# A change to a kernel

A Trainium2 kernel in raw Bass. Each change is traced through the code before it is run; then its result is given, and at the end why.

## The inputs

From the reference program:

~~~python
D_MODEL = 1024
BATCH = 1
SEQ = 1024
DEPTH = 2
DEC_BATCH = 8
DEC_SEQ = 1
PAST_LEN = 2048
PAGE_SIZE = 128
N_MIXERS = 2
N_ATTN_LAYERS = (DEPTH + 1) // 2
N_CONV_LAYERS = DEPTH // 2
N_HEADS = 16
HEAD_DIM = D_MODEL // N_HEADS
CONV_WIDTH = 3
D_FF = -(-8 * D_MODEL // (3 * 256)) * 256
Q_BLOCK = 128
RMS_EPS = 1e-6
FORGET_BIAS_INIT = 3.0
NEG_INF = -1e30
kernel_name = "fox_shortconv_hybrid_step"
_drawn_inputs = setup_inputs
def setup_inputs(seed: int = 0) -> dict:
    key = jax.random.key(seed)
    ks = jax.random.split(key, 24)
    n_pages = PAST_LEN // PAGE_SIZE
    n_used = DEC_BATCH * n_pages
    n_pool = n_used + (n_used + 3) // 4
    f32 = jnp.float32
    nrm = lambda k, shape, scale: jax.random.normal(k, shape, f32) * scale
    page_table = jax.random.permutation(ks[6], n_pool)[:n_used].reshape(DEC_BATCH, n_pages).astype(jnp.int32)
    return {
        "x_prompt": nrm(ks[0], (BATCH, SEQ, D_MODEL), 1.0),
        "x_sample": nrm(ks[1], (DEC_BATCH, DEC_SEQ, D_MODEL), 1.0),
        "cache_k": nrm(ks[2], (N_ATTN_LAYERS, n_pool, PAGE_SIZE, N_HEADS, HEAD_DIM), 1.0),
        "cache_v": nrm(ks[3], (N_ATTN_LAYERS, n_pool, PAGE_SIZE, N_HEADS, HEAD_DIM), 1.0),
        "cache_logf": jax.nn.log_sigmoid(FORGET_BIAS_INIT + nrm(ks[4], (N_ATTN_LAYERS, n_pool, PAGE_SIZE, N_HEADS), 1.0)),
        "state_conv": nrm(ks[5], (N_CONV_LAYERS, DEC_BATCH, CONV_WIDTH - 1, D_MODEL), 1.0),
        "page_table": page_table,
        "norm_mix": 1.0 + nrm(ks[7], (DEPTH, D_MODEL), 0.02),
        "norm_ffn": 1.0 + nrm(ks[8], (DEPTH, D_MODEL), 0.02),
        "w_ffn_in": nrm(ks[9], (DEPTH, D_MODEL, 2 * D_FF), D_MODEL ** -0.5),
        "w_ffn_out": nrm(ks[10], (DEPTH, D_FF, D_MODEL), D_FF ** -0.5),
        "norm_final": 1.0 + nrm(ks[11], (D_MODEL,), 0.02),
        "attn_w_qkvf": nrm(ks[12], (N_ATTN_LAYERS, D_MODEL, 3 * D_MODEL + N_HEADS), D_MODEL ** -0.5),
        "attn_b_f": FORGET_BIAS_INIT + nrm(ks[13], (N_ATTN_LAYERS, N_HEADS), 0.1),
        "attn_w_o": nrm(ks[14], (N_ATTN_LAYERS, D_MODEL, D_MODEL), D_MODEL ** -0.5),
        "conv_w_in": nrm(ks[15], (N_CONV_LAYERS, D_MODEL, 3 * D_MODEL), D_MODEL ** -0.5),
        "conv_kernel": nrm(ks[16], (N_CONV_LAYERS, CONV_WIDTH, D_MODEL), CONV_WIDTH ** -0.5),
        "conv_w_out": nrm(ks[17], (N_CONV_LAYERS, D_MODEL, D_MODEL), D_MODEL ** -0.5),
    }
def setup_inputs(seed=0):
    import zlib
    import numpy as np
    out = dict(_drawn_inputs(seed))
    spreads = {}
    factors = {}
    for name, (base, spread) in spreads.items():
        noise = np.random.default_rng([zlib.crc32(name.encode()), seed]).standard_normal(out[name].shape)
        drawn = base * np.exp(spread * noise) if base else spread * noise
        out[name] = __import__('jax').numpy.asarray(drawn.astype(out[name].dtype))
    for name, factor in factors.items():
        out[name] = (out[name] * factor).astype(out[name].dtype)
    return out
~~~

## The kernel

This version passes the check below. Parts that the changes do not touch are left out, as marked.

~~~python
from contextlib import ExitStack, contextmanager
import concourse.bass as bass
from concourse import mybir
F32 = mybir.dt.float32
F32R = mybir.dt.float32r
BF16 = mybir.dt.bfloat16
I32 = mybir.dt.int32
ALU = mybir.AluOpType
ACT = mybir.ActivationFunctionType
X_AXIS = mybir.AxisListType.X
P = 128
NEG_INF = -1e30
RMS_EPS = 1e-6
class Count:
    def __init__(self, semaphore, step=1):
        self.sem, self.step, self.value, self.ups = semaphore, step, 0, 0
    def up(self):
        self.value = self.value + self.step
        self.ups += 1
        return self.value
# ... lines 21 to 37 left out
):
    _, S, D = x_prompt.shape
    NSEQ = x_sample.shape[0]
    _, POOL, PAGE, H, DH = cache_k.shape
    NPG = page_table.shape[1]
    DFF = w_ffn_out.shape[1]
    T = S + NSEQ
    KT = D // P
# ... lines 46 to 48 left out
    BANK = 512
    NPAIR = H // 2
    QS = DH ** -0.5
    NPAGES = NSEQ * NPG
    KSLOT, VSLOT = 4, 2
# ... lines 54 to 60 left out
    v_pages = cache_v.rearrange("l g p h d -> (l g) p (h d)")
# ... lines 62 to 70 left out
    x_spill = nc.dram_tensor("x_spill", [KT, P, T], F32, kind="Internal").ap()
    o_spill = nc.dram_tensor("o_spill", [KT, P, S], F32, kind="Internal").ap()
    q_spill = nc.dram_tensor("q_spill", [NSEQ, D], F32, kind="Internal").ap()
    def w_tile(w, row, kts, col):
        return w[row:row + kts * P, bass.ds(col, P)].rearrange("(k p) c -> p k c", p=P)
    ctx = ExitStack()
    with ctx:
        def sb(name, shape, dt, stack=ctx):
            return stack.enter_context(nc.sbuf_tensor(name, shape, dt))
        def sem(name):
            return ctx.enter_context(nc.semaphore(name))
        PS = ctx.enter_context(nc.psum_tensor("PS", [P, 8 * BANK], F32))
        def group(s):
            return PS[:, 3 * s * BANK:3 * (s + 1) * BANK].rearrange("p (b n) -> p b n", b=NB)[:, :, 0:TB]
        def bank(n, a=0, b=BANK):
            return PS[:, n * BANK + a:n * BANK + b]
        def blocks(ap):
            return ap.rearrange("p (b n) -> p b n", b=NB)
        RS_TAIL = 5 * BANK + 400
# ... lines 90 to 92 left out
        a_hi = sb("a_hi", [P, KT, T], F32R)
        a_lo = sb("a_lo", [P, KT, T], F32R)
# ... lines 95 to 97 left out
        rinv = sb("rinv", [P, T], F32)
# ... lines 99 to 101 left out
        o_smp = sb("o_smp", [P, KT, NSEQ], F32)
        eps = sb("eps", [P, 1], F32)
        att = ExitStack()
        s_bias = sb("s_bias", [P, H, NPAGES], F32, att)
        s_new = sb("s_new", [P, NSEQ, H], F32, att)
        negcum = sb("negcum", [P, S], F32R, att)
# ... lines 108 to 111 left out
        zeros = sb("zeros", [P, P], F32, att)
        pages_sb = sb("pages_sb", [1, NPAGES], I32, att)
        with ExitStack() as front:
# ... lines 115 to 121 stand in the diff
            small = sb("small", [P, 8], F32, front)
            bf_col = sb("bf_col", [H, 1], F32, front)
            wseg = [sb(f"wseg{s}", [P, KT, 256], F32, front) for s in range(2)]
            q_s = sb("q_s", [NSEQ, D], F32, front)
            k_s = sb("k_s", [NSEQ, D], F32, front)
            lt = sb("lt", [P, (TT + 1) * H], F32, front)
            page_col = sb("page_col", [P, 1], I32, front)
            suffix = sb("suffix", [P, P], F32, front)
            owner = sb("owner", [NSEQ, P], F32, front)
            tot = sb("tot", [P, H], F32, front)
            snew_row = sb("snew_row", [NSEQ, H], F32, front)
            negd = sb("negd", [NSEQ, NSEQ], F32, front)
            mask_f = sb("mask_f", [P, P], F32, front)
        with ExitStack() as front2:
            lf = sb("lf", [P, PAGE * H], F32, front2)
            lc = sb("lc", [P, PAGE * H], F32, front2)
            gz = sb("gz", [H, T], F32, front2)
            ge = sb("ge", [H, T], F32, front2)
            gw = sb("gw", [H, T], F32, front2)
            gd = sb("gd", [H, T], F32, front2)
        with ExitStack() as loop:
            q_hi = sb("q_hi", [P, S], F32R, loop)
            q_lo = sb("q_lo", [P, S], F32R, loop)
            k_hi = sb("k_hi", [P, S], F32R, loop)
            k_lo = sb("k_lo", [P, S], F32R, loop)
            qv_raw = sb("qv_raw", [P, T], F32, loop)
            k_raw = sb("k_raw", [P, T], F32, loop)
# ... lines 149 to 151 left out
            probs = [sb(f"probs{n}", [P, S], F32, loop) for n in range(4)]
            pt_hi = [sb(f"pt_hi{n}", [P, BANK], F32R, loop) for n in range(2)]
            pt_lo = [sb(f"pt_lo{n}", [P, BANK], F32R, loop) for n in range(2)]
            sel = [sb(f"sel{h}", [P, P], F32R, loop) for h in range(2)]
            kpage = sb("kpage", [P, KSLOT, D], F32, loop)
            vpage = sb("vpage", [P, VSLOT, D], F32, loop)
            q_bc = sb("q_bc", [P, D], F32, loop)
            o_pair = sb("o_pair", [P, S], F32, loop)
# ... lines 160 to 162 left out
            s_raw = sb("s_raw", [P, NPG, H], F32, loop)
            z = sb("z", [P, NPG + 1, H], F32, loop)
            ps = sb("ps", [P, NPG + 1, H], F32, loop)
# ... lines 166 to 172 left out
        x_res = sb("x_res", [P, KT, T], F32)
        b_hi = sb("b_hi", [P, KT, T], F32R)
        b_lo = sb("b_lo", [P, KT, T], F32R)
        t0 = sb("t0", [P, T], F32)
        t1 = sb("t1", [P, T], F32)
        t2 = sb("t2", [P, T + 2], F32)
        t3 = sb("t3", [P, T], F32)
# ... lines 180 to 193 left out
        misc_in = sem("misc_in")
        lf_in = sem("lf_in")
        vec_t = sem("vec_t")
# ... lines 197 to 203 stand in the diff
        sqa = sem("sqa")
        rs = sem("rs")
        rq = sem("rq")
# ... lines 207 to 240 left out
        pvd = sem("pvd")
        ocp = sem("ocp")
        oad = sem("oad")
# ... lines 244 to 249 stand in the diff
        vfr = sem("vfr")
        sa1 = sem("sa1")
        sa2 = sem("sa2")
# ... lines 253 to 255 left out
        sa6 = sem("sa6")
        sa7 = sem("sa7")
        sa8 = sem("sa8")
# ... lines 259 to 265 stand in the diff
        xin = sem("xin")
        sil = sem("sil")
        prd = sem("prd")
# ... lines 269 to 275 left out
        NORMS = dict(mix0=0, mix1=1, ffn0=2, ffn1=3, final=4)
        TAP = 5
        PREV = 8
        steps16 = [(h, t) for h in range(2) for t in range(TT)]
        POOL_K = (1, 2, 4, 5, 6, 7, 8, 9, 10, 11, 12, 13, 14, 15)
# ... lines 281 to 300 stand in the diff
            wl = [Count(w_lod[s]) for s in range(2)]
            def load_w(s, src, kts=KT, cols=P, first=False):
                if not first:
                    sp.wait_ge(w_lod[s], wl[s].up())
                sp.dma_start(raw[s][:, 0:kts, 0:cols], src).then_inc(w_raw[s], 16)
            load_w(0, w_qkvf[:, 3 * D:3 * D + H].rearrange("(k p) c -> p k c", p=P), cols=H, first=True)
            load_w(1, w_tile(w_qkvf, 0, KT, D), first=True)
            NSEG = 3 * D // 256
            for n in range(NSEG):
# ... lines 310 to 316 stand in the diff
                sp.dma_start(wseg[n % 2][:, :, :],
                             w_qkvf[:, n * 256:(n + 1) * 256].rearrange("(k p) c -> p k c", p=P)).then_inc(wsg[n % 2], 16)
            sp.wait_ge(sme, NSEG)
# ... lines 320 to 324 left out
                         lt[:, 0:TT * H].rearrange("p (t h) -> p t h", h=H)).then_inc(out0, 16)
            sp.dma_start(logf_sample.rearrange("l b o h -> (l b o) h"),
                         lt[0:NSEQ, TT * H:(TT + 1) * H]).then_inc(out0, 16)
# ... lines 328 to 335 stand in the diff
                return sp.value_load(pages_sb[0:1, bass.ds(n, 1)], min_val=0, max_val=POOL - 1)
            def load_k(i, g, fresh):
                if not fresh:
                    sp.wait_ge(kfr, kf.up())
                src = k_pages[bass.ds(page_id(i * NPG + g), 1), :, :].rearrange("a p n -> p (a n)")
                sp.dma_start(kpage[:, g % KSLOT, :], src).then_inc(kin[g % KSLOT], 16)
            def load_v(b, g, fresh):
                if not fresh:
                    sp.wait_ge(vfr, vf.up())
                src = v_pages[bass.ds(page_id(b * NPG + g), 1), :, :].rearrange("a p n -> p (a n)")
                sp.dma_start(vpage[:, g % VSLOT, :], src).then_inc(vin[g % VSLOT], 16)
            def pair(i, first=False, v_fresh=False, last=False):
# ... lines 348 to 350 left out
                if not first:
                    sp.wait_ge(kfr, kf.value + KSLOT)
                    sp.dma_start(q_bc[:, :], q_spill[bass.ds(i, 1), :].to_broadcast([P, D])).then_inc(qbi, 16)
                for g in range(KEYS_IN_PROJECTION):
                    load_k(i, g, first and g < KSLOT)
                    if g == 3 and not first:
                        load_v(i - 1, 0, v_fresh)
                        load_v(i - 1, 1, v_fresh)
                for n in range(16):
                    if n % 2 == 0 and n // 2 < NPG - KEYS_IN_PROJECTION:
                        load_k(i, KEYS_IN_PROJECTION + n // 2, False)
                    if n >= 2 and not first:
                        load_v(i - 1, n, False)
# ... lines 364 to 366 left out
                        load_w(0, w_tile(w_o, 0, KT, 0) if last else w_tile(w_qkvf, 0, KT, i * P + P))
            pair(0, first=True)
            pair(1, v_fresh=True)
# ... lines 370 to 385 stand in the diff
                    load_w(0, w_tile(w, row, kts, i * (2 * P)), kts)
                    load_w(1, w_tile(w, row, kts, i * (2 * P) + P), kts)
            def ffn_loads(l):
# ... lines 389 to 410 left out
        def _(gp):
# ... lines 412 to 426 left out
            then(gp.affine_select(out=suffix[:, :], in_=suffix[:, :], compare_op=ALU.is_ge, fill=0.0, base=NPG - 1,
                                  pattern=[[NPG, NSEQ], [0, NPG]], channel_multiplier=-1))
            then(gp.affine_select(out=owner[:, :], in_=ones[0:NSEQ, :], compare_op=ALU.is_ge, fill=0.0, base=0,
                                  pattern=[[1, P]], channel_multiplier=-NPG))
            gp.affine_select(out=owner[:, :], in_=owner[:, :], compare_op=ALU.is_ge, fill=0.0, base=NPG - 1,
                             pattern=[[-1, P]], channel_multiplier=NPG).then_inc(cst, 1)
# ... lines 433 to 447 left out
            def low(s, kts=KT, cols=P):
                gp.wait_ge(w_hid[s], wh[s].up())
                gp.tensor_tensor(w_lo[s][:, 0:kts, 0:cols], raw[s][:, 0:kts, 0:cols],
                                 w_hi[s][:, 0:kts, 0:cols].bitcast(F32), ALU.subtract).then_inc(w_lod[s], 1)
            sums = Count(sqa)
            def add_squares(total, tile, first=False):
                gp.wait_ge(sqr, sq.up())
# ... lines 455 to 465 left out
            gp.wait_ge(ftr, KT)
            gp.wait_ge(vec_t, 1)
            gp.indirect_dma_start(out=lf[:, :], out_offset=None, in_=logf_pages,
                                  in_offset=bass.IndirectOffsetOnAxis(ap=page_col[:, 0:1], axis=0)).then_inc(lf_in, 16)
# ... lines 470 to 473 left out
            def multiply(g):
                kp[g % KSLOT].up()
                if g in POOL_K:
                    gp.wait_ge(kin[g % KSLOT], kp[g % KSLOT].value)
                    gp.tensor_tensor(kpage[:, g % KSLOT, :], kpage[:, g % KSLOT, :], q_bc[:, :], ALU.mult)\
# ... lines 479 to 493 left out
            with counted_loop(gp, 1, NPAIR, {qb: 1, wh[0]: 2, wh[1]: 1,
                                             **{kp[n]: 4 for n in range(KSLOT)}}) as i:
                pair(False)
            z3 = t2[:, 0:T]
            rsc = Count(rs)
            def out_lows(last=False, final=False):
                def turn(more=True):
                    for s in range(2):
                        if more:
                            low(s)
                        if final:
                            add_squares(z3, t3[:, :])
# ... lines 506 to 515 left out
            hi_c = Count(bhi)
            def ffn_lows(last):
                for c, n in enumerate(CHUNKS):
                    with counted_loop(gp, 0, n, {wh[0]: 1, wh[1]: 1, hi_c: 1}) as j:
                        low(0)
                        low(1)
                        gp.wait_ge(bhi, hi_c.up())
                        gp.tensor_tensor(b_lo[:, bass.ds(j, 1), :].rearrange("p a t -> p (a t)"), t1[:, :],
                                         b_hi[:, bass.ds(j, 1), :].rearrange("p a t -> p (a t)").bitcast(F32),
                                         ALU.subtract).then_inc(blo, 1)
                    end = c == len(CHUNKS) - 1
                    out_lows(last=last and end, final=end)
# ... lines 528 to 533 stand in the diff
                for r in range(6):
                    low(r % 2)
            hi_c.value = hi_c.value + KT
            gp.wait_ge(blo, hi_c.value)
# ... lines 538 to 540 left out
        def _(act):
# ... lines 542 to 548 left out
            def high(s, cols=P, fresh=False):
# ... lines 550 to 552 left out
                act.activation(w_hi[s][:, :, 0:cols], raw[s][:, :, 0:cols], ACT.Copy).then_inc(w_hid[s], 1)
            act.wait_ge(x_in, 16)
            act.wait_ge(cst, 7)
            then(act.activation(sqt[0][0:NSEQ, 0:D], xsmp[:, :], ACT.Square, accum_out=small[0:NSEQ, 0:1]))
            act.activation(small[0:NSEQ, 1:2], small[0:NSEQ, 0:1], ACT.Sqrt, bias=eps[0:NSEQ, :],
                           scale=1.0 / D).then_inc(rsm, 1)
            sa, fe, rd = ctr(sqa, fev, rs)
            def normed(m, x, norm, square_to):
                act.activation(a_hi[:, m, :] if isinstance(m, int) else
                               a_hi[:, bass.ds(m, 1), :].rearrange("p a t -> p (a t)"),
                               x, ACT.Copy, scale=vecs[:, m, NORMS[norm]:NORMS[norm] + 1] if isinstance(m, int) else
                               vecs[:, bass.ds(m, 1), NORMS[norm]:NORMS[norm] + 1].rearrange("p a o -> p (a o)"))\
                   .then_inc(ahi, 1)
                squares(x, square_to)
            def squares_free():
                act.wait_ge(sqa, sa.value)
            def squares(x, square_to):
                act.activation(square_to, x, ACT.Square).then_inc(sqr, 1)
                sa.up()
            def roots():
                act.wait_ge(rs, rd.up())
                act.activation(rinv[:, S:T], PS[:, RS_TAIL:RS_TAIL + NSEQ], ACT.Sqrt, bias=eps[:, :],
                               scale=1.0 / D).then_inc(rq, 1)
                act.activation(rinv[:, 0:S], PS[:, 6 * BANK:8 * BANK], ACT.Sqrt, bias=eps[:, :],
                               scale=1.0 / D).then_inc(rq, 1)
            act.wait_ge(vec_d, 1)
            for m in range(KT):
# ... lines 580 to 586 stand in the diff
            roots()
            high(0)
            act.wait_ge(fz, 1)
# ... lines 590 to 599 left out
            def pair(i, first=False, sample=True):
                high(0)
                act.wait_ge(ev[0], evc[0].up())
                act.activation(q_hi[:, :], qv_raw[:, 0:S], ACT.Copy).then_inc(qkv_h, 1)
                act.wait_ge(ev[1], evc[1].up())
                act.activation(k_hi[:, :], k_raw[:, 0:S], ACT.Copy).then_inc(qkv_h, 1)
# ... lines 606 to 611 left out
                for n in range(2):
                    act.wait_ge(tkt, tk.up())
                    act.activation(k_tok[:, 4 * n:4 * n + 4, :], bank(4 + n).rearrange("p (t c) -> p t c", c=P),
                                   ACT.Copy).then_inc(tke, 1)
                    then_count()
                act.wait_ge(tke, tkv.value)
                act.dma_start(k_out[:, :, bass.ds(i * P, P)], k_tok[:, :, :]).then_inc(ktd, 16)
                slot = [0]
                def exponentials(n, t):
# ... lines 621 to 625 left out
                    act.activation(probs[(n % 2) * 2 + t % 2][:, 0:w],
                                   PS[:, 2 * (t % 2) * BANK:2 * (t % 2) * BANK + w], ACT.Exp,
                                   bias=nmax[:, k:k + 1], accum_out=lsum[:, k:k + 1]).then_inc(exd, 1)
                def v_rows():
                    if not first:
                        act.wait_ge(vtd, vd.up())
                    for n in range(2):
                        act.wait_ge(tkt, tk.up())
                        act.activation(v_tok[:, 4 * n:4 * n + 4, :], bank(4 + n).rearrange("p (t c) -> p t c", c=P), ACT.Copy)
# ... lines 635 to 641 left out
                    act.dma_start(v_out[:, :, bass.ds(i * P, P)], v_tok[:, :, :]).then_inc(vtd, 16)
                def high_transposed(g, n):
# ... lines 644 to 646 left out
                    act.activation(pt_hi[slot[0] % 2][:, :], bank(4 + slot[0] % 2), ACT.Copy).then_inc(pth, 1)
                    slot[0] += 1
                def output_half(n):
# ... lines 650 to 656 left out
                    act.activation(o_tmp[h * DH:(h + 1) * DH, :], PS[rows[0]:rows[1], 6 * BANK:6 * BANK + 256],
                                   ACT.Copy).then_inc(ocp, 1)
# ... lines 659 to 677 left out
                act.dma_start(o_spill[bass.ds(i, 1), :, :].rearrange("a p t -> p (a t)"), o_pair[:, :]).then_inc(osp, 16)
# ... lines 679 to 683 left out
            with counted_loop(act, 1, NPAIR, {wr[0]: 2, wr[1]: 1, done[0]: 2, done[1]: 1, evc[0]: 2, evc[1]: 1, tk: 4, tkv: 4,
                                              mx: 16, ptc: 20, pv: 20, oac: 8, kd: 1, vd: 1, s5: 1,
                                              opd: 20}) as i:
                pair(i)
            act.wait_ge(sa5, s5.up())
            act.activation(ps[:, :, :], z[:, :, :], ACT.Exp).then_inc(sa6, 1)
# ... lines 690 to 696 stand in the diff
                def turn(i, more=True):
                    for s in range(2):
                        if more:
                            high(s)
                        if norm:
# ... lines 702 to 704 left out
                            if norm == "final":
                                squares(x, t3[:, :])
                            else:
                                normed(2 * i + s, x, norm, t3[:, :])
# ... lines 709 to 720 left out
            def ffn_highs(norm):
                for c, n in enumerate(CHUNKS):
                    with counted_loop(act, 0, n, {wr[0]: 1, wr[1]: 1, done[0]: 1, done[1]: 1, evc[0]: 1, evc[1]: 1,
# ... lines 724 to 726 left out
                        act.activation(t0[:, :], t0[:, :], ACT.Silu).then_inc(sil, 1)
# ... lines 728 to 730 left out
                        act.activation(tile(b_hi, j), t1[:, :], ACT.Copy).then_inc(bhi, 1)
# ... lines 732 to 735 left out
            with counted_loop(act, 0, KT // 2, {wr[0]: 3, wr[1]: 3, done[0]: 3, done[1]: 3, evc[0]: 3, evc[1]: 3,
                                                pr: 2}) as i:
                for r in range(6):
                    high(r % 2)
                    evc[r % 2].up()
                    if r % 3 == 2:
                        act.wait_ge(prd, pr.up())
                        act.activation(tile(b_hi, 2 * i + r // 3), t3[:, :], ACT.Copy).then_inc(bhi, 1)
            for n in range(2):
                act.wait_ge(cvp, 1)
                act.activation(t0[0:2 + NSEQ, n * BANK:(n + 1) * BANK], PS[0:2 + NSEQ, (6 + n) * BANK:(7 + n) * BANK],
                               ACT.Copy).then_inc(cvc, 1)
            act.wait_ge(cvc, 2)
            act.dma_start(conv_prompt.rearrange("l o j d -> (l o j) d"), t0[0:2, 0:D]).then_inc(outs, 16)
            act.dma_start(conv_sample[0, :, 1, :], t0[2:2 + NSEQ, 0:D]).then_inc(outs, 16)
# ... lines 751 to 764 left out
        def _(pe):
# ... lines 766 to 792 left out
            for k in range(KT):
# ... lines 794 to 796 left out
                if k >= 2:
                    pe.wait_ge(fev, k - 1)
# ... lines 799 to 801 left out
                pe.transpose(PS[:, base + S:base + T], xsmp[:, k * P:(k + 1) * P], ident[0:NSEQ, 0:NSEQ])\
                  .then_inc(ftr, 1)
# ... lines 804 to 813 left out
            pe.wait_ge(fev, KT)
# ... lines 815 to 817 left out
            def gate_rows():
# ... lines 819 to 821 left out
                pe.transpose(PS[0:NSEQ, 3 * BANK + TT * H:3 * BANK + (TT + 1) * H], gz[:, S:T], ident[0:H, 0:H])\
# ... lines 823 to 831 left out
            for n in range(3 * D // 256):
# ... lines 833 to 835 left out
                for k in range(KT):
                    ins = pe.matmul(PS[0:NSEQ, (6 + n % 2) * BANK:(6 + n % 2) * BANK + 256], hs[:, k, :],
# ... lines 838 to 853 left out
            vi = [Count(vin[n], 16) for n in range(VSLOT)]
            so = Count(so1)
            def sample_max():
                pe.wait_ge(sa1, s1.up())
                pe.transpose(PS[0:H, 7 * BANK + S_MAX:7 * BANK + S_MAX + P], zmax[:, :], ident[:, :]).then_inc(sa2, 1)
# ... lines 859 to 862 left out
            def quadrant(j, a, b):
                return PS[32 * j:32 * j + HQ, 7 * BANK + a:7 * BANK + b]
            def sample_sum():
                pe.wait_ge(sa7, s7.up())
                for j in range(4):
                    ins = pe.matmul(quadrant(j, S_SUM, S_SUM + 1), psum_s[:, HQ * j:HQ * (j + 1)], ones[:, 0:1],
                                    start=True, stop=True)
# ... lines 870 to 878 stand in the diff
                    pe.matmul(quadrant(j, S_OUT, S_OUT + 256), ps[0:NSEQ, NPG, HQ * j:HQ * (j + 1)],
                              v_s[:, 256 * j:256 * (j + 1)], start=False, stop=True)
            def sample_turn():
# ... lines 882 to 888 left out
            def scores(h, t):
                base = 2 * (t % 2) * BANK
                r = rows(h)
                width = max(256, P * (t + 1))
                spans = [(0, min(BANK, width))] + ([(BANK, max(BANK + 256, width))] if width > BANK else [])
                q = slice(t * P, (t + 1) * P)
                for a, b in spans:
                    out = PS[:, base + a:base + b]
# ... lines 897 to 901 left out
                    if diagonal:
                        ins = pe.matmul(PS[:, base + t * P:base + (t + 1) * P], ident_b[:, :], mask_b[:, :],
                                        start=False, stop=True)
                ins.then_inc(sd, 1)
            def transpose_group(n, g, slot):
                for k in range(2):
                    for t in range(2):
                        future = g == n % 4 and k > t
                        src = zeros[:, :] if future else probs[(n % 2) * 2 + t][:, (2 * g + k) * P:(2 * g + k + 1) * P]
                        ins = pe.transpose(bank(4 + slot % 2, (2 * k + t) * P, (2 * k + t + 1) * P), src, ident[:, :])
                ins.then_inc(ptd, 1)
            def value_group(h, jj, g, slot, new=False):
# ... lines 914 to 916 left out
                for k in range(2):
                    kt = 2 * g + k
                    v = v_pack[:, kt, h, :, :].rearrange("p a d -> p (a d)")
                    pe.matmul(PS[:, 6 * BANK:6 * BANK + 256], v, pt_hi[slot % 2][:, 256 * k:256 * (k + 1)],
                              start=kt == 0, stop=False)
                    ins = pe.matmul(PS[:, 6 * BANK:6 * BANK + 256], v, pt_lo[slot % 2][:, 256 * k:256 * (k + 1)],
                                    start=False, stop=kt == 2 * jj + 1)
                ins.then_inc(pvd, 1)
            def transposes(src, n):
                for t in range(4):
                    ins = pe.transpose(bank(4 + n, t * P, (t + 1) * P), src[:, (4 * n + t) * P:(4 * n + t + 1) * P],
                                       ident[:, :])
                ins.then_inc(tkt, 1)
            def pair(first=False, sample=True, last=False):
# ... lines 931 to 954 left out
                slot = 0
                for n in range(9):
# ... lines 957 to 966 left out
                    if n < 8:
                        score(0)
                        if n > 0 and sample:
                            value_page(2 * n)
                    elif sample:
                        value_new()
                        sample_sum()
                    if n > 0:
# ... lines 975 to 980 left out
                        for g in range(min(2, jj + 1)):
                            transpose_group(n - 1, g, slot + g)
                    if n < 8:
                        score(1)
                    elif not last:
# ... lines 986 to 991 left out
                    if n > 0:
                        for g in range(jj + 1):
                            if n == 8 and not last:
                                product_steps(0, a_hi, a_lo, range(2 * g, 2 * g + 2))
                            value_group(h, jj, g, slot + g, first and n == 1)
                            if g + 2 <= jj:
                                transpose_group(n - 1, g + 2, slot + g + 2)
                            if g == 0 and n < 8 and sample:
                                value_page(2 * n + 1)
                        slot += jj + 1
# ... lines 1002 to 1006 left out
            with counted_loop(pe, 1, NPAIR - 1, {
                    s1: 1, s3: 1, s6: 1, s7: 1, so: 1, ql: 2, tl: 2, te: 4, ex: 16, pn: 16, pl: 20, oa: 8, se: 1,
                    wlo[0]: 2, wlo[1]: 1, evd[0]: 2, evd[1]: 1, **{vi[n]: 8 for n in range(VSLOT)}}) as i:
                pair()
            pair(last=True)
            sample_max()
# ... lines 1013 to 1019 stand in the diff
            bl = Count(blo)
            def out_product(kts):
                product(0, b_hi, b_lo, kts, parts=bl)
                product(1, b_hi, b_lo, kts)
                with counted_loop(pe, 1, KT // 2, {wlo[0]: 1, wlo[1]: 1, evd[0]: 1, evd[1]: 1}) as i:
                    product(0, b_hi, b_lo, kts)
                    product(1, b_hi, b_lo, kts)
            def next_norm():
                pe.wait_ge(ev[1], evd[1].value + 1)
                sum_squares(t2)
# ... lines 1030 to 1056 left out
            for m in range(KT):
                ins = pe.transpose(PS[0:2 + NSEQ, 6 * BANK + m * P:6 * BANK + (m + 1) * P], conv_rows[:, m, :], ident[:, :])
# ... lines 1059 to 1064 left out
            for m in range(KT):
# ... lines 1066 to 1069 left out
                base = 3 * s * BANK
                for t in range(TT):
                    pe.transpose(PS[:, base + t * P:base + (t + 1) * P], x_res[:, m, t * P:(t + 1) * P], ident[:, :])
                pe.transpose(PS[0:NSEQ, base + 2 * BANK:base + 2 * BANK + P], x_res[:, m, S:T], ident[:, :])\
                  .then_inc(ytt, 1)
        @block.vector
        def _(dve):
# ... lines 1077 to 1082 left out
            def low_normed(m, x, norm):
                dve.wait_ge(ahi, ah.up())
                if isinstance(m, int):
                    out, hi, g = a_lo[:, m, :], a_hi[:, m, :], vecs[:, m, NORMS[norm]:NORMS[norm] + 1]
                else:
                    out = a_lo[:, bass.ds(m, 1), :].rearrange("p a t -> p (a t)")
                    hi = a_hi[:, bass.ds(m, 1), :].rearrange("p a t -> p (a t)")
                    g = vecs[:, bass.ds(m, 1), NORMS[norm]:NORMS[norm] + 1].rearrange("p a o -> p (a o)")
                dve.scalar_tensor_tensor(out=out, in0=x, scalar=g, in1=hi.bitcast(F32), op0=ALU.mult,
                                         op1=ALU.subtract).then_inc(alo, 1)
# ... lines 1093 to 1103 left out
            dve.tensor_copy(vecs[:, :, :].rearrange("p k r -> p (k r)"), PS[:, 6 * BANK:6 * BANK + 24 * KT])\
               .then_inc(vec_d, 1)
            dve.tensor_copy(ident_b[:, :], ident[:, :])
            dve.tensor_copy(mask_b[:, :], mask_f[:, :])
            dve.wait_ge(rsm, 1)
# ... lines 1109 to 1124 stand in the diff
            reciprocals()
            def segment(n):
                dve.wait_ge(smm, n + 1)
                dst = (q_s, k_s, v_s)[n // 4]
                dve.tensor_scalar(dst[:, n % 4 * 256:(n % 4 + 1) * 256],
                                  PS[0:NSEQ, (6 + n % 2) * BANK:(6 + n % 2) * BANK + 256], small[0:NSEQ, 2:3],
# ... lines 1131 to 1145 left out
            then(dve.tensor_scalar(gw[:, :], gw[:, :], 1.0, None, ALU.subtract))
            then(dve.tensor_scalar(sqt[0][0:H, :], gw[:, :], 0.0, None, ALU.is_equal))
            then(dve.tensor_tensor(gw[:, :], gw[:, :], sqt[0][0:H, :], ALU.add))
# ... lines 1149 to 1154 left out
            then(dve.tensor_tensor(ge[:, :], ge[:, :], sqt[0][0:H, :], ALU.mult))
            segment(6)
            then(dve.tensor_tensor(gw[:, :], gw[:, :], ge[:, :], ALU.add))
            dve.scalar_tensor_tensor(out=gz[:, :], in0=gz[:, :], scalar=0.0, in1=gw[:, :], op0=ALU.min,
                                     op1=ALU.subtract).then_inc(lgt_in, 1)
            dve.wait_ge(lgt_in, 1)
            segment(7)
            then(dve.memset(sqt[0][:, :], 1.0))
            then(dve.tensor_tensor_scan(ge[:, 0:S], sqt[0][0:H, 0:S], gz[:, 0:S], 0.0, ALU.mult, ALU.add))
            then(dve.tensor_scalar(ge[:, 0:S], ge[:, 0:S], -1.0, None, ALU.mult))
# ... lines 1165 to 1167 left out
            dve.tensor_copy(lt[0:NSEQ, TT * H:(TT + 1) * H], PS[0:NSEQ, 3 * BANK + TT * H:3 * BANK + (TT + 1) * H])\
# ... lines 1169 to 1183 left out
            dve.tensor_tensor(lf[:, :].rearrange("p (r h) -> p r h", h=H),
                              tot[:, :].unsqueeze(1).to_broadcast([P, PAGE, H]),
                              lc[:, :].rearrange("p (r h) -> p r h", h=H), ALU.subtract).then_inc(lcb, 1)
# ... lines 1187 to 1215 left out
            def key_page(g, first):
                slot = kpage[:, g % KSLOT, :]
                dve.wait_ge(kin[g % KSLOT], kp[g % KSLOT].up())
# ... lines 1219 to 1224 left out
                dve.tensor_reduce(s_raw[:, g, :], slot.rearrange("p (h d) -> p h d", d=DH), X_AXIS, ALU.add)\
                   .then_inc(kfr, 1)
                kf.up()
            def sample_scores(b):
                dve.wait_ge(kfr, kf.value)
# ... lines 1230 to 1238 left out
            def sample_shift():
                dve.wait_ge(sa4, s4.up())
                dve.tensor_tensor(z[:, :, :], z[:, :, :], bank(7, S_SPREAD, S_SPREAD + H).unsqueeze(1).to_broadcast([P, NPG + 1, H]),
                                  ALU.subtract).then_inc(sa5, 1)
# ... lines 1243 to 1249 left out
            def sample_output(b):
                dve.wait_ge(so2, s9.up())
                for c in range(2):
                    for e in range(2):
                        r = slice(e * DH, (e + 1) * DH)
                        src = bank(7, S_OUT + c * P, S_OUT + (c + 1) * P).rearrange("p (j n) -> p j n", n=32)
# ... lines 1256 to 1258 left out
            def pair(i, first=False, sample=True):
# ... lines 1260 to 1266 left out
                dve.tensor_tensor(q_lo[:, :], qv_raw[:, 0:S], q_hi[:, :].bitcast(F32), ALU.subtract).then_inc(qkv_l, 1)
# ... lines 1268 to 1280 left out
                dve.tensor_tensor(k_lo[:, :], k_raw[:, 0:S], k_hi[:, :].bitcast(F32), ALU.subtract).then_inc(qkv_l, 1)
# ... lines 1282 to 1291 left out
                slot = [0]
# ... lines 1293 to 1310 left out
                def low_transposed(g, n):
# ... lines 1312 to 1314 left out
                    dve.tensor_tensor(pt_lo[slot[0] % 2][:, :], bank(4 + slot[0] % 2),
                                      pt_hi[slot[0] % 2][:, :].bitcast(F32), ALU.subtract).then_inc(ptl, 1)
# ... lines 1317 to 1333 left out
                for n in range(10):
# ... lines 1335 to 1348 left out
                    elif n == 8 and sample:
# ... lines 1350 to 1362 left out
            def sel_col(i, h):
                return sel_id[:, bass.ds(2 * i + h, 1)]
# ... lines 1365 to 1368 left out
            with counted_loop(dve, 1, NPAIR, {
                    qh: 2, ex: 16, pt: 20, oc: 8, kf: 16, km: len(POOL_K), s2: 1, s4: 1, s6: 1, s8: 1, s9: 1, te: 4, qb: 1,
                    ow: 1, sdc: 16, pvc: 20, qlc: 2, evc[0]: 2, evc[1]: 1, done[0]: 2, done[1]: 1,
                    steps: NPG - len(POOL_K) + 16 + 3, **{kp[n]: 4 for n in range(KSLOT)}}) as i:
# ... lines 1373 to 1375 left out
            sample_shift()
            sample_sums()
            sample_scale()
# ... lines 1379 to 1393 stand in the diff
            bl.value = KT
            def tile(t, m):
                return t[:, bass.ds(m, 1), :].rearrange("p a t -> p (a t)")
            def out_adds(norm=None):
# ... lines 1398 to 1400 left out
                with counted_loop(dve, 0, KT // 2, per) as i:
                    for s in range(2):
# ... lines 1403 to 1406 left out
                        if norm and norm != "final":
                            low_normed(2 * i + s, x, norm)
# ... lines 1409 to 1412 left out
            def ffn(norm):
                for c, n in enumerate(CHUNKS):
                    with counted_loop(dve, 0, n, {done[0]: 1, done[1]: 1, evc[0]: 1, evc[1]: 1, sl: 1, prc: 1,
                                                  bl: 1}) as j:
                        dve.wait_ge(blo, bl.value)
                        read_out(0, t0[:, :]).then_inc(ev[0], 1)
                        evc[0].up()
                        read_out(1, t1[:, :]).then_inc(ev[1], 1)
                        dve.wait_ge(ev[1], evc[1].up())
                        dve.wait_ge(sil, sl.up())
                        dve.tensor_tensor(t1[:, :], t1[:, :], t0[:, :], ALU.mult).then_inc(prd, 1)
# ... lines 1424 to 1428 left out
            then(dve.memset(t2[:, 0:2], 0.0))
            bh.value = bh.value + HID
            with counted_loop(dve, 0, KT // 2, {done[0]: 3, done[1]: 3, evc[0]: 3, evc[1]: 3, prc: 2, bh: 2, bl: 2,
                                                steps: 2 * 6}) as i:
                for m in range(2):
                    f = 2 * i + m
                    def vec(a, b=None, f=f):
                        return vecs[:, bass.ds(f, 1), a:b or a + 1].rearrange("p a o -> p (a o)")
                    dve.wait_ge(blo, bl.value)
                    read_out(m, t0[:, :]).then_inc(ev[m], 1)
                    evc[m].up()
                    read_out(1 - m, t1[:, :]).then_inc(ev[1 - m], 1)
                    evc[1 - m].up()
                    read_out(m, t2[:, 2:T + 2]).then_inc(ev[m], 1)
# ... lines 1443 to 1456 left out
                    dve.tensor_tensor(t3[:, :], t3[:, :], t0[:, :], ALU.mult).then_inc(prd, 1)
                    dve.wait_ge(prd, prc.up())
                    dve.wait_ge(bhi, bh.up())
                    dve.tensor_tensor(tile(b_lo, f), t3[:, :], tile(b_hi, f).bitcast(F32), ALU.subtract).then_inc(blo, 1)
# ... lines 1461 to 1470 left out
def kernel(**inputs):
# ... lines 1472 to 1481 left out
    db, ds, _ = inputs["x_sample"].shape
# ... lines 1483 to 1491 left out
~~~

## The check

Each version is built for the chip and then run in the instruction-level simulator with its race detector on. The run must end, and the outputs must be finite and agree with the reference within bounds. A version can fail by a data race, a semaphore race, a deadlock, NaN or inf, wrong values, a read of memory that it has not written, or a refusal by the build. The simulator fills memory that was never written with NaN and refuses most reads of bytes that still belong to an earlier tile.

## Change 1, to the kernel above

~~~diff
--- before.py
+++ after.py
@@ -115,7 +115,7 @@
             xtok = sb("xtok", [P, TT, D], F32, front)
             xsmp = sb("xsmp", [NSEQ, D], F32, front)
             vrow = sb("vrow", [24, D], F32, front)
-            xf = [sb(f"xf{s}", [P, T], F32, front) for s in range(2)]
+            xf = [sb(f"xf{s}", [P, T], F32, front) for s in range(3)]
             sqt = [sb(f"sqt{n}", [P, T], F32, front) for n in range(2)]
             sqs0 = sb("sqs0", [P, T], F32, front)
             hs = sb("hs", [P, KT, NSEQ], F32, front)
@@ -197,7 +197,7 @@
         vec_d = sem("vec_d")
         ftr = sem("ftr")
         fev = sem("fev")
-        xsp = [sem(f"xsp{s}") for s in range(2)]
+        xsp = [sem(f"xsp{s}") for s in range(3)]
         ahi = sem("ahi")
         alo = sem("alo")
         sqr = sem("sqr")
@@ -244,6 +244,7 @@
         osp = sem("osp")
         kin = [sem(f"kin{n}") for n in range(KSLOT)]
         vin = [sem(f"vin{n}") for n in range(VSLOT)]
+        lin = [sem(f"lin{n}") for n in range(KSLOT + VSLOT)]
         qbi = sem("qbi")
         kml = sem("kml")
         kfr = sem("kfr")
@@ -259,7 +260,7 @@
         so1 = sem("so1")
         so2 = sem("so2")
         sa9 = sem("sa9")
-        oin = [sem(f"oin{s}") for s in range(2)]
+        oin = [sem(f"oin{s}") for s in range(4)]
         oas = sem("oas")
         bhi = sem("bhi")
         blo = sem("blo")
@@ -281,20 +282,26 @@
         KEYS_IN_PROJECTION = 8
         S_OUT, S_SUM, S_MAX, S_SPREAD = 0, 256, 272, 400
         HQ = H // 4
+        def last_slot(g):
+            n = g % (KSLOT + VSLOT)
+            return (kpage[:, n, :] if n < KSLOT else vpage[:, n - KSLOT, :]), KSLOT + VSLOT
         def ctr(*sems):
             return [Count(s) for s in sems]
         block = ctx.enter_context(nc.Block())
         @block.sync
         def _(sp):
-            for c in range(KT // 2):
+            def load_x(c):
                 sp.dma_start(xtok[:, :, 2 * P * c:2 * P * (c + 1)], x_tok[:, :, 2 * P * c:2 * P * (c + 1)])\
                   .then_inc(x_c[c], 16)
+            load_x(0)
             sp.dma_start(xsmp[:, :], x_smp).then_inc(x_in, 16)
             sp.dma_start(vrow[0:2, :], norm_mix).then_inc(vrow_in, 16)
             sp.dma_start(vrow[2:4, :], norm_ffn).then_inc(vrow_in, 16)
             sp.dma_start(vrow[4:5, :], norm_final.rearrange("(o d) -> o d", o=1)).then_inc(vrow_in, 16)
             sp.dma_start(vrow[TAP:TAP + 3, :], conv_kernel.rearrange("l j d -> (l j) d")).then_inc(vrow_in, 16)
             sp.dma_start(vrow[PREV:24, :], state_conv.rearrange("l b j d -> (l b j) d")).then_inc(vrow_in, 16)
+            for c in range(1, KT // 2):
+                load_x(c)
             sp.dma_start(pages_sb[:, :], page_table.rearrange("b (o g) -> o (b g)", o=1)).then_inc(misc_in, 16)
             sp.dma_start(page_col[:, :], page_table.rearrange("b (g o) -> (b g) o", o=1)).then_inc(misc_in, 16)
             sp.dma_start(bf_col[:, :], attn_b_f.rearrange("l (h o) -> (l h) o", o=1)).then_inc(misc_in, 16)
@@ -310,7 +317,7 @@
                 if n == 2:
                     for m in range(KT):
                         sp.wait_ge(fev, m + 1)
-                        sp.dma_start(x_spill[m, :, :], xf[m % 2][:, :]).then_inc(xsp[m % 2], 16)
+                        sp.dma_start(x_spill[m, :, :], xf[m % 3][:, :]).then_inc(xsp[m % 3], 16)
                     load_w(0, w_tile(w_qkvf, 0, KT, 0))
                 if n >= 2:
                     sp.wait_ge(smm, n - 1)
@@ -328,8 +335,8 @@
             sp.wait_ge(ready, 1)
             sp.wait_ge(out0, 64)
             sp.wait_ge(qsp, 16)
-            sp.wait_ge(xsp[0], 16 * KT // 2)
-            sp.wait_ge(xsp[1], 16 * KT // 2)
+            for n in range(3):
+                sp.wait_ge(xsp[n], 16 * len(range(n, KT, 3)))
             sp.wait_ge(misc_in, 48)
             kf, vf = ctr(kfr, vfr)
             def page_id(n):
@@ -370,16 +377,24 @@
             with counted_loop(sp, 2, NPAIR - 1, {wl[0]: 2, wl[1]: 1, kf: 16, vf: 16}) as i:
                 pair(i)
             pair(NPAIR - 1, last=True)
-            for n in range(NPG):
-                load_v(NPAIR - 1, n, False)
+            for g in range(NPG):
+                slot, n_slots = last_slot(g)
+                if g < KSLOT:
+                    sp.wait_ge(kfr, NPAGES - KSLOT + g + 1)
+                elif g < n_slots:
+                    sp.wait_ge(vfr, NPAGES - NPG - n_slots + g + 1)
+                else:
+                    sp.wait_ge(vfr, NPAGES - NPG + g - n_slots + 1)
+                src = v_pages[bass.ds(page_id((NSEQ - 1) * NPG + g), 1), :, :].rearrange("a p n -> p (a n)")
+                sp.dma_start(slot, src).then_inc(lin[g % n_slots], 16)
             sp.wait_ge(osp, 16 * NPAIR)
             sp.wait_ge(sa9, NSEQ)
             sp.wait_ge(ktd, 16 * NPAIR)
             sp.wait_ge(vtd, 16 * NPAIR)
             for m in range(KT):
-                if m >= 2:
-                    sp.wait_ge(blo, m - 1)
-                sp.dma_start((t0, t1)[m % 2][:, 0:S], o_spill[m, :, :]).then_inc(oin[m % 2], 16)
+                if m >= 4:
+                    sp.wait_ge(blo, m - 3)
+                sp.dma_start((t0, t1, t2, t3)[m % 4][:, 0:S], o_spill[m, :, :]).then_inc(oin[m % 4], 16)
             sp.dma_start(x_res[:, :, :], x_spill.rearrange("k p t -> p k t")).then_inc(xin, 16)
             def out_loads(w, row, kts, first_pair=0):
                 with counted_loop(sp, first_pair, KT // 2, {wl[0]: 1, wl[1]: 1}) as i:
@@ -528,6 +543,7 @@
             hi_c.value = KT
             gp.wait_ge(oad, 8 * NPAIR)
             gp.wait_ge(sa9, NSEQ)
+            gp.wait_ge(blo, KT)
             out_lows(final=True)
             ffn_lows(False)
             with counted_loop(gp, 0, KT // 2, {wh[0]: 3, wh[1]: 3}) as i:
@@ -580,7 +596,7 @@
                 if m >= 2:
                     act.wait_ge(sqa, m - 1)
                 act.wait_ge(fev, fe.up())
-                normed(m, xf[m % 2][:, :], "mix0", sqt[m % 2][:, :])
+                normed(m, xf[m % 3][:, :], "mix0", sqt[m % 2][:, :])
                 if m == 0:
                     high(0, cols=H, fresh=True)
                     high(1, fresh=True)
@@ -690,7 +706,7 @@
             oc = Count(oas)
             for m in range(KT):
                 act.wait_ge(oas, oc.up())
-                act.activation(b_hi[:, m, :], (t0, t1)[m % 2][:, :], ACT.Copy).then_inc(bhi, 1)
+                act.activation(b_hi[:, m, :], (t0, t1, t2, t3)[m % 4][:, 0:T], ACT.Copy).then_inc(bhi, 1)
             def tile(t, m):
                 return t[:, bass.ds(m, 1), :].rearrange("p a t -> p (a t)")
             def out_highs(norm, last=False):
@@ -870,9 +886,11 @@
                 ins.then_inc(sa8, 1)
             def value_page(g):
                 pe.wait_ge(vin[g % VSLOT], vi[g % VSLOT].up())
+                page_product(g, vpage[:, g % VSLOT, :])
+            def page_product(g, page):
                 for j in range(4):
                     ins = pe.matmul(quadrant(j, S_OUT, S_OUT + 256), ps[:, g, HQ * j:HQ * (j + 1)],
-                                    vpage[:, g % VSLOT, 256 * j:256 * (j + 1)], start=g == 0, stop=False)
+                                    page[:, 256 * j:256 * (j + 1)], start=g == 0, stop=False)
                 ins.then_inc(vfr, 1)
             def value_new():
                 for j in range(4):
@@ -1013,7 +1031,9 @@
             sample_spread()
             pe.wait_ge(sa6, s6.up())
             for g in range(NPG):
-                value_page(g)
+                slot, n_slots = last_slot(g)
+                pe.wait_ge(lin[g % n_slots], 16 * (g // n_slots + 1))
+                page_product(g, slot)
             value_new()
             sample_sum()
             sample_turn()
@@ -1109,16 +1129,17 @@
             dve.reciprocal(small[0:NSEQ, 2:3], small[0:NSEQ, 1:2])
             dve.wait_ge(vec_d, 1)
             alc = Count(alo)
-            for m in range(KT):
-                s = m % 2
-                dve.wait_ge(ftr, m + 1)
-                if m >= 2:
-                    dve.wait_ge(xsp[s], 16 * (m // 2))
-                    dve.wait_ge(sqr, m - 1)
-                    dve.wait_ge(alo, m - 1)
-                dve.tensor_copy(xf[s][:, :], PS[:, 3 * s * BANK:3 * s * BANK + T]).then_inc(fev, 1)
-                dve.wait_ge(fev, m + 1)
-                low_normed(m, xf[s][:, :], "mix0")
+            for m in range(KT + 1):
+                if m < KT:
+                    dve.wait_ge(ftr, m + 1)
+                    if m >= 3:
+                        dve.wait_ge(xsp[m % 3], 16 * (m // 3))
+                        dve.wait_ge(sqr, m - 2)
+                        dve.wait_ge(alo, m - 2)
+                    dve.tensor_copy(xf[m % 3][:, :], PS[:, 3 * (m % 2) * BANK:3 * (m % 2) * BANK + T]).then_inc(fev, 1)
+                if m > 0:
+                    dve.wait_ge(fev, m)
+                    low_normed(m - 1, xf[(m - 1) % 3][:, :], "mix0")
             dve.wait_ge(alo, KT)
             dve.tensor_tensor(hs[:, :, :], a_hi[:, :, S:T].bitcast(F32), a_lo[:, :, S:T].bitcast(F32), ALU.add)\
                .then_inc(hsd, 1)
@@ -1379,15 +1400,17 @@
             sample_output(NSEQ - 1)
             bh = Count(bhi)
             dve.wait_ge(sa9, NSEQ)
-            for m in range(KT):
-                t = (t0, t1)[m % 2]
-                if m >= 2:
-                    dve.wait_ge(blo, m - 1)
-                dve.wait_ge(oin[m % 2], 16 * (m // 2 + 1))
-                dve.tensor_copy(t[:, S:T], o_smp[:, m, :]).then_inc(oas, 1)
-                dve.wait_ge(oas, m + 1)
-                dve.wait_ge(bhi, bh.up())
-                dve.tensor_tensor(b_lo[:, m, :], t[:, :], b_hi[:, m, :].bitcast(F32), ALU.subtract).then_inc(blo, 1)
+            for m in range(KT + 1):
+                if m < KT:
+                    if m >= 4:
+                        dve.wait_ge(blo, m - 3)
+                    dve.wait_ge(oin[m % 4], 16 * (m // 4 + 1))
+                    dve.tensor_copy((t0, t1, t2, t3)[m % 4][:, S:T], o_smp[:, m, :]).then_inc(oas, 1)
+                if m > 0:
+                    dve.wait_ge(oas, m)
+                    dve.wait_ge(bhi, bh.up())
+                    dve.tensor_tensor(b_lo[:, m - 1, :], (t0, t1, t2, t3)[(m - 1) % 4][:, 0:T],
+                                      b_hi[:, m - 1, :].bitcast(F32), ALU.subtract).then_inc(blo, 1)
             dve.wait_ge(blo, KT)
             dve.wait_ge(xin, 16)
             bl = Count(blo)
~~~

### Trace

1. The diff, hunk by hunk.
- `xf` goes from 2 to 3 tiles of [P, T] F32, which is 1032*4 = 4128 bytes more per partition in `front`.
- `xsp` becomes 3 semaphores, `lin` adds 6, `oin` goes from 2 to 4: 9 more in all.
- `last_slot(g)` maps g % 6 to `kpage` 0..3, then `vpage` 0..1.
- sp issues `x_tok` chunk 0 first and chunks 1..3 after the `vrow` loads.
- The spill uses `xf[m % 3]`, and sp's final `xsp` waits change.
- The last sample's 16 value pages use `last_slot` and `lin`; waits are on `kfr` and `vfr`.
- The `o_spill` reloads rotate over t0..t3 with `blo` lag 4.
- gp gains `wait_ge(blo, KT)`; act reads `xf[m % 3]` and the four t tiles.
- pe splits out `page_product`.
- dve software-pipelines the first norm and the `b_lo` loop by one tile.

2. Do the reordered loads starve anyone? Each chunk has its own `x_c[c]`, and `vrow_in`, `x_in` and `misc_in` keep the same increments. sp has no wait between these DMAs, so all are issued.

3. First norm, dve, by hand.
- m=0: `ftr`>=1, copy to xf0, `fev`=1.
- m=1: copy to xf1, then `wait_ge(fev, 1)` and low_normed(0) from xf0.
- m=2: copy to xf2, then low_normed(1).
- m=3: waits `xsp[0]`>=16, `sqr`>=1, `alo`>=1, then overwrites xf0. Tile 0 was its only user: spill 0 gives 16, its square gives sqr 1, its low gives alo 1, issued in trip 1. Act's scaled copy of tile 0 is covered too, because low_normed(0) waits `ahi` before raising `alo`.
- m=6: `xsp[0]`>=32 (spills 0 and 3), `sqr`>=4, `alo`>=4, all for tile 3.
- m=7: `xsp[1]`>=32 (tiles 1 and 4), counts 5.
- m=8: only `fev`>=8 and low_normed(7) from xf[1]. Tile 7 sits in 7 % 3 = 1, which agrees.

4. Can step 3 stall? At trip m the required `alo` is m-2, while lows 0..m-2 (m-1 of them) have been issued. `sqr`>=m-2 needs act to have squared tile m-3; act needs `fev` m-2 and `sqa` from gp, neither held by this wait. The spill needs `fev` m-2 and sp reaches it at n=2, before its `smm` wait. No cycle forms.

5. PSUM in that loop: the copy reads 3*(m % 2)*BANK, and pe waits `fev` >= k-1 before transposing tile k into the half used by k-2. fev = k-1 counts copies 0..k-2, so the copy has left the half.

6. Final `xsp` waits: len(range(0,8,3)) = 3, range(1,8,3) = 3, range(2,8,3) = 2, so 48, 48 and 32. Spills land as tiles 0,3,6 / 1,4,7 / 2,5. The totals agree.

7. Does the 4128-byte shift in `front` upset space or overlays? `front` is closed before `front2` and `loop`, so they share addresses. `front` sums to xtok 32768, xsmp and vrow 8192, xf 12384, sqt and sqs0 12384, wseg 16384, q_s and k_s 8192, and about 2.5 KiB of small tiles: about 93 KB. The printed `loop` tiles alone (q/k 16384, raws 8256, probs 16384, pt 8192, sel 1024, kpage 16384, vpage 8192, q_bc and o_pair 8192, s_raw/z/ps 3200) are about 86 KB, with `k_tok`, `v_tok`, `v_pack` and `o_tmp` still to add. The peak therefore hardly moves.

8. Overlay hazards: new neighbours of `loop` tiles include the third xf tile and the shifted wseg, q_s, k_s, lt. sp's page loads sit behind `ready`, `out0` 64, `qsp` 16, all three `xsp`, and `misc_in`. The third xf tile has the same last readers as the other two: act, dve, and a spill that sp now waits for. The engine-side waits at the start of the pair phase and the incrementer of `ready` are left out, so this closes only as far as those printed waits reach.

9. Last value pages, sp. g=0: `kfr` >= 128-4+0+1 = 125. dve raises `kfr` once per key page, so 125 means page 124 (g=12 of sample 7, slot 0) is reduced. g=3 asks for 128, page 127, slot 3. gp's in-place multiply comes before the reduce through `kml`. The total of 128 agrees with sp's `kf.value + KSLOT`, which is 16i at pair i.

10. g=4: `vfr` >= 128-16-6+5 = 111, page 14 of sample 6, vpage slot 0. g=5: 112, page 15, slot 1. g=6: 113, the last sample's page 0, which used kpage 0, the slot being refilled. g=15: 122, page 9, slot 3, and 15 % 6 = 3. `page_product` keeps `.then_inc(vfr, 1)`.

11. pe: `lin[g % 6]` >= 16*(g//6+1). Slot 0 gets 16, 32, 48 for g = 0, 6, 12, with each refill after the earlier page was consumed, so two loads never share one count. Is kpage legal as moving operand? It is F32 [P, 256] in SBUF, as vpage is; `start=g == 0` is unchanged. `vi` and `vf` are not used afterwards.

12. Deadlock there? sp reaches `kfr` 128 after issuing all sample 7 keys and sample 6 values in `pair(NPAIR - 1, last=True)`. Those `kfr` and `vfr` increments do not need the last value pages.

13. `o_spill` reload: now t2 and t3 are written right after sp's waits, earlier than before. Do they still hold live loop data? By address they fall 99072 + 8256 bytes past the start of x_res, around vpage, q_bc and o_pair. vpage and kpage are finished before `so1`/`so2` and hence before `sa9` = NSEQ. q_bc is finished at `kfr` 128, which sp waited on directly. The o_pair reads end at `osp` 128. `ktd` and `vtd` cover the token tiles. z, ps and their sums feed the sample output counted by `sa9`.

14. dve `b_lo` loop: m=0 waits `oin[0]` 16 and copies the tail, `oas`=1. m=1: tail 1, then `oas`>=1, `bhi`>=1, `b_lo` 0, `blo`=1. m=4: `blo`>=1, `oin[0]`>=32. m=7: `blo`>=4, `oin[3]`>=32. m=8: `b_lo` 7 from t3, `blo`=8. sp refills tile 4 at `blo`>=1; that low waited `bhi`, so act's read has ended too. Act advances on `oas`, needing only the tail copy.

15. t2 is [P, T+2]; sp writes 0:S, dve S:T, and readers take 0:T, so no unwritten column is read.

16. Does t2/t3 reuse in the output projection collide? gp uses `z3 = t2` and reads t3, now after `wait_ge(blo, KT)`. Eight `blo` increments come from dve and none needs gp to pass that line; gp's own increments come later. Act's squares into t3 need x updated by dve, which follows `dve.wait_ge(blo, KT)`; act's exact wait is in left-out lines.

17. x_res is now loaded after `blo`>=5 instead of 6. Its addresses under `att` and `loop` were already released by the `osp`/`sa9` waits, and `pages_sb` was last read by sp itself.

18. Weighing: every count comes out exact and each reuse has a wait. The riskiest new access is the DMA of the last value pages into `kpage`, closed by `sp.wait_ge(kfr, NPAGES - KSLOT + g + 1)`; next is the early write of t2/t3, closed by the `osp` and `sa9` waits. The residual doubt is the unprinted overlay waits. A pass is forecast.

Verdict before the run: it passes the check (chance of passing: 86 in 100).

### Result

The version passed the check.

## Why change 1 passed

A near version failed with a semaphore race:

~~~text
SemaphoreRace: DVE (I-12483) waits for semaphore $127 xsp0 >= 16, which can be met by SP (I-70) (incremented it to 16) and also by SP (I-74) (incremented it to 32): on hardware the wait may pass after either.
~~~

From that version to this one (the hunks that bear on the fault; 10 others are left out):

~~~diff
--- before.py
+++ after.py
@@ -198,5 +198,5 @@
         ftr = sem("ftr")
         fev = sem("fev")
-        xsp = [sem(f"xsp{s}") for s in range(2)]
+        xsp = [sem(f"xsp{s}") for s in range(3)]
         ahi = sem("ahi")
         alo = sem("alo")
@@ -314,5 +318,5 @@
                     for m in range(KT):
                         sp.wait_ge(fev, m + 1)
-                        sp.dma_start(x_spill[m, :, :], xf[m % 3][:, :]).then_inc(xsp[m % 2], 16)
+                        sp.dma_start(x_spill[m, :, :], xf[m % 3][:, :]).then_inc(xsp[m % 3], 16)
                     load_w(0, w_tile(w_qkvf, 0, KT, 0))
                 if n >= 2:
@@ -332,6 +336,6 @@
             sp.wait_ge(out0, 64)
             sp.wait_ge(qsp, 16)
-            sp.wait_ge(xsp[0], 16 * KT // 2)
-            sp.wait_ge(xsp[1], 16 * KT // 2)
+            for n in range(3):
+                sp.wait_ge(xsp[n], 16 * len(range(n, KT, 3)))
             sp.wait_ge(misc_in, 48)
             kf, vf = ctr(kfr, vfr)
@@ -1117,5 +1134,5 @@
                     dve.wait_ge(ftr, m + 1)
                     if m >= 3:
-                        dve.wait_ge(xsp[(m - 3) % 2], 16 * ((m - 3) // 2 + 1))
+                        dve.wait_ge(xsp[m % 3], 16 * (m // 3))
                         dve.wait_ge(sqr, m - 2)
                         dve.wait_ge(alo, m - 2)
~~~

The easiest place to break is the three-tile rotation of `xf`. A tile may be overwritten only after its own spill has landed, so no other spill that is unordered with it may be able to meet the wait; a semaphore that follows the tile ensures this here.

In the near version the spill already read `xf[m % 3]` but raised `xsp[m % 2]`, so spills 0 and 2 both raised `xsp0`. At m=3 dve waited `xsp0 >= 16` for spill 0. Copy 2 had already been issued ahead of that wait, and its `fev` = 3 lets sp issue spill 2. Either spill could meet the wait, likely the two SP increments named, to 16 and to 32.

This version raises `xsp[m % 3]` and waits `dve.wait_ge(xsp[m % 3], 16 * (m // 3))`. At m=3 the next spill on that semaphore is spill 3. It needs `fev` >= 4, which the copy after this wait raises, so one spill per semaphore is outstanding. The closing waits of 48, 48 and 32 match three, three and two spills.

The two-tile kernel was safe with `m % 2` because spill 2 needed the copy behind dve's m=2 wait.

The message reports the hazard, and the Trainium skill's DMA page gives the rule: two DMAs in flight on one semaphore can fill a count early, so each in-flight slot gets its own.

`lin` and `oin` likewise have one semaphore per slot.

The trace in hindsight. The forecast was right. Steps 3 and 6 cover the lines at issue: they recount the dve waits on `xsp` and sp's totals of 48, 48 and 32 correctly. Step 3 checks which spills fill each count, but never asks whether a later spill could be in flight on that semaphore; only step 11 asks this, for `lin`.

Step 17 is false: "after `blo`>=5 instead of 6". The last reload is m=7 and waits `m - 3`, so 4.

Step 8 rested on left-out waits. In step 13 the position "around vpage, q_bc and o_pair" cannot be formed without the left-out `loop` tiles. Step 16 left act's exact wait open. The pass settles these overlay doubts for the simulator's run only; no run shows the chip.

To carry over. When a DMA's buffer rotation deepens, check whether its semaphores rotate with the same modulus, and in any case that the next DMA's increment of a semaphore is ordered after the wait for the previous one or after the increments which that wait counts.
